# A change to a kernel

A Trainium2 kernel in Tile. Each change is traced through the code before it is run; then its result is given, and at the end why.

## The inputs

From the reference program:

~~~python
D_MODEL = 1024
BATCH = 1
SEQ = 256
DEPTH = 2
N_MIXERS = 2
A_CONFIGS = ((128, 1), (512, 4), (2048, 16))
A_GROUPS = len(A_CONFIGS)
A_HEADS = 16
A_HEAD_DIM = D_MODEL // A_HEADS
A_WIDTH = A_HEADS * A_HEAD_DIM
N_BUCKETS = 32
MAX_DISTANCE = 2048
B_HEADS = 4
B_DK = D_MODEL // 2 // B_HEADS
B_DV = D_MODEL // B_HEADS
B_QK = B_HEADS * B_DK
B_V = B_HEADS * B_DV
B_GATE_RANK = 16
B_TAU = 16.0
B_CHUNK = 64
B_IN = 2 * B_QK + B_V + B_GATE_RANK + B_V
D_FF = 2816
CONV_W = 3
EPS = 1e-6
NEG_INF = -1e30
N_A = (DEPTH + 1) // 2
N_B = DEPTH // 2
kernel_name = "hybrid_dilated_gla_convffn"
_drawn_inputs = setup_inputs
def setup_inputs(seed: int = 0) -> dict:
    key = jax.random.key(seed)
    ks = jax.random.split(key, 24)
    f32 = jnp.float32
    nrm = lambda k, shape, s: jax.random.normal(k, shape, f32) * s
    D = D_MODEL
    return {
        "x": nrm(ks[0], (BATCH, SEQ, D), 1.0),
        "c": nrm(ks[1], (BATCH, D), 1.0),
        "w_in_a": nrm(ks[2], (N_A, D, A_GROUPS * 3 * A_WIDTH), D ** -0.5),
        "w_out_a": nrm(ks[3], (N_A, A_WIDTH, D), A_WIDTH ** -0.5),
        "rel_bias": nrm(ks[4], (N_BUCKETS, A_GROUPS * A_HEADS), 0.5),
        "w_in_b": nrm(ks[5], (N_B, D, B_IN), D ** -0.5),
        "w_gate_b": nrm(ks[6], (N_B, B_GATE_RANK, B_QK), B_GATE_RANK ** -0.5),
        "b_gate_b": nrm(ks[7], (N_B, B_QK), 0.1),
        "gnorm_b": 1.0 + nrm(ks[8], (N_B, B_DV), 0.02),
        "w_out_b": nrm(ks[9], (N_B, B_V, D), B_V ** -0.5),
        "norm_mix": 1.0 + nrm(ks[10], (DEPTH, D), 0.02),
        "norm_ffn": 1.0 + nrm(ks[11], (DEPTH, D), 0.02),
        "w_ada": nrm(ks[12], (DEPTH, D, 6 * D), 0.5 * D ** -0.5),
        "b_ada": nrm(ks[13], (DEPTH, 6 * D), 0.02),
        "w_up": nrm(ks[14], (DEPTH, D, 2 * D_FF), D ** -0.5),
        "conv_w": nrm(ks[15], (DEPTH, CONV_W, 2 * D_FF), CONV_W ** -0.5),
        "conv_b": nrm(ks[16], (DEPTH, 2 * D_FF), 0.02),
        "w_down": nrm(ks[17], (DEPTH, D_FF, D), D_FF ** -0.5),
        "norm_final": 1.0 + nrm(ks[18], (D,), 0.02),
    }
def setup_inputs(seed=0):
    import zlib
    import numpy as np
    out = dict(_drawn_inputs(seed))
    spreads = {}
    factors = {'b_gate_b': 6.001,
     'gnorm_b': 8.0,
     'norm_mix': 6.756,
     'norm_ffn': 6.659,
     'conv_b': 6.834,
     'norm_final': 2.894}
    for name, (base, spread) in spreads.items():
        noise = np.random.default_rng([zlib.crc32(name.encode()), seed]).standard_normal(out[name].shape)
        drawn = base * np.exp(spread * noise) if base else spread * noise
        out[name] = __import__('jax').numpy.asarray(drawn.astype(out[name].dtype))
    for name, factor in factors.items():
        out[name] = (out[name] * factor).astype(out[name].dtype)
    return out
~~~

## The kernel

This version passes the check below. Parts that the changes do not touch are left out, as marked.

~~~python
import math
from contextlib import ExitStack, contextmanager
import numpy as np
import concourse.bass as bass
import concourse.tile as tile
from concourse import mybir
from concourse.masks import make_identity
from concourse._compat import with_exitstack
F32 = mybir.dt.float32
EXP_LN = "natural_log_exp_and_others"
F32R = mybir.dt.float32r
U32 = mybir.dt.uint32
AF = mybir.ActivationFunctionType
ALU = mybir.AluOpType
P = 128
D = 1024
T = 256
KT = D // P
E = 64
NPAIR = 8
NG = 3
FF = 2816
NFF = FF // P
NH_B = 4
CH = 64
EPS = 1e-6
NEG = -1e30
CONFIGS = ((128, 1), (512, 4), (2048, 16))
N_BUCKETS = 32
MAX_DISTANCE = 2048
ROWS = ((0, 512), (2, 128), (1, 128))
NROW = 768
KEYS = T + 2 * CH
C_BADA = 0
C_NMIX = C_BADA + 96
C_NFFN = C_NMIX + 16
C_NFIN = C_NFFN + 16
C_BG = C_NFIN + 8
C_GN = C_BG + 4
C_CW = C_GN + 2
C_CB = C_CW + 2 * 3 * 44
C_END = C_CB + 2 * 44
ADA_ORDER = [x for kt in range(KT) for x in ((0, kt), (1, kt))]
# ... lines 44 to 47 left out
def trunk(ctx: ExitStack, tc: tile.TileContext, I, out):
    nc = tc.nc
    PSUM = bass.MemoryType.PSUM
    const = ctx.enter_context(tc.tile_pool(name="const", bufs=1))
    state = ctx.enter_context(tc.tile_pool(name="state", bufs=1))
    wraw = ctx.enter_context(tc.tile_pool(name="wraw", bufs=4))
    wspl = ctx.enter_context(tc.tile_pool(name="wspl", bufs=3))
    tmp = ctx.enter_context(tc.tile_pool(name="tmp", bufs=3))
    psum = ctx.enter_context(tc.tile_pool(name="psum", bufs=2, space=PSUM))
    dram = ctx.enter_context(tc.tile_pool(name="dram", bufs=1, space=bass.MemoryType.DRAM))
    cycle = iter("pstspsts" * 1000)
    def bank(name="ps", tag=None):
        tag = tag or next(cycle)
        return psum.tile([P, 512], F32, tag=tag, name=name, bufs={"p": 2, "s": 4, "t": 2}[tag])
    mm = nc.tensor.matmul
    def exp_ln_after(last):
        with tc.issue_after(last.ins):
            nc.scalar.preload_act_table_set(EXP_LN)
    c_row = wspl.tile([P, 2048], F32, tag="whi", name="c_row")
    nc.scalar.dma_start(c_row[:1, :D], I["c"])
    x_all = state.tile([P, KT, T], F32, name="x_all")
    x = [x_all[:, kt, :] for kt in range(KT)]
    for i in range(2):
        nc.sync.dma_start(x_all[:, 4 * i : 4 * i + 4, :], I["xR"][:, 4 * i : 4 * i + 4, :])
    small = const.tile([P, C_END], F32, name="small")
    nc.scalar.dma_start(small[:, :C_CW], I["small"][:, :C_CW])
    tab = const.tile([33, 48], F32, name="tab")
    nc.scalar.dma_start(tab[:32, :], I["rel_bias"])
    nc.vector.memset(tab[32:33, :], 1.0)
    oh = wspl.tile([P, 2048], F32, tag="whi", name="oh")
    nc.scalar.dma_start(oh[:33, :NROW], I["onehot"])
    def col(at):
        return small[:, at : at + 1]
    ones_d = const.tile([P, P], F32, name="ones_d")
    nc.vector.memset(ones_d, 1.0 / D)
    eps = const.tile([P, 1], F32, name="eps")
    nc.vector.memset(eps, EPS)
    ident = const.tile([P, P], F32, name="ident")
    make_identity(nc, ident)
    one_b = const.tile([P, 32], F32, name="one_b")
    def scale_terms(sub):
        at = C_BADA + 24 * sub + 8
        b = small[:, at : at + 96].rearrange("p (l k) -> p l k", l=2)[:, :, 0:KT]
        g = small[:, (C_NMIX, C_NFFN)[sub] :][:, 0:16].rearrange("p (l k) -> p l k", l=2)
        return nc.vector.scalar_tensor_tensor(one_b[:, 16 * sub : 16 * sub + 16].rearrange("p (l k) -> p l k", l=2), b, 1.0, g,
                                              op0=ALU.add, op1=ALU.mult)
    c_bc = const.tile([P, D], F32, name="c_bc")
    for n in range(2):
        ps = bank("cb", "t")
        last_c = mm(ps, ones_d[:1, :], c_row[:1, 512 * n : 512 * n + 512], start=True, stop=True)
        silu = nc.scalar.activation(c_bc[:, 512 * n : 512 * n + 512], ps, AF.Silu, scale=float(D))
    mod = {}
    def ada_chunk(l, n, dmas=1):
        raw = wraw.tile([P, 2048], F32, tag="raw", name="ada_raw")
        for i in range(dmas):
            c = slice(2048 * i // dmas, 2048 * (i + 1) // dmas)
            nc.sync.dma_start(raw[:, c], I["w_ada"][l, n][:, c])
        for s in range(2):
            piece, kt = ADA_ORDER[2 * n + s]
            dot = tmp.tile([P, 1], F32, tag="dot", name="dot", bufs=4)
            w = raw[:, D * s : D * s + D]
            nc.vector.tensor_tensor_reduce(
                w, w, c_bc, op0=ALU.mult, op1=ALU.add, scale=1.0, scalar=0.0, accum_out=dot,
            )
            m = state.tile([P, 1], F32, tag=f"mod{l}{piece}{kt}", name="mod")
            b = col(C_BADA + 48 * l + 8 * piece + kt)
            if piece in (1, 4):
                g = col((C_NMIX if piece == 1 else C_NFFN) + 8 * l + kt)
                b1 = (16 if piece == 4 else 0) + 8 * l + kt
                last = nc.scalar.activation(m, dot, AF.Identity, scale=g, bias=one_b[:, b1 : b1 + 1])
            else:
                last = nc.scalar.activation(m, dot, AF.Identity, bias=b)
            mod[l, piece, kt] = m
        return last
    last_load, copied, last_lo = [None], [None], [None]
    def split(src, n, dmas=1, after=((), ()), late=(), low=()):
        raw = wraw.tile([P, 2048], F32, tag="raw", name="raw")
        for i in range(dmas):
            c = slice(n * i // dmas, n * (i + 1) // dmas)
            last_load[0] = nc.sync.dma_start(raw[:, c], src[:, c])
        hi = wspl.tile([P, 2048], F32R, tag="whi", name="whi")
        lo = wspl.tile([P, 2048], F32R, tag="wlo", name="wlo")
        for i in range(0, n, n // 2):
            c = slice(i, i + n // 2)
            with behind(*after[i > 0]):
                copied[0] = nc.scalar.copy(hi[:, c], raw[:, c])
        for i in range(0, n, n // 2):
            c = slice(i, i + n // 2)
            with behind(*(late if i else low)):
                last_lo[0] = nc.vector.tensor_tensor(lo[:, c], raw[:, c], hi[:, c].bitcast(F32), op=ALU.subtract)
        return hi, lo
    def mm3(ps, a, b, start, stop):
        mm(ps, a[0], b[0], start=start, stop=False)
        mm(ps, a[0], b[1], start=False, stop=False)
        return mm(ps, a[1], b[0], start=False, stop=stop)
    def hpart(name, dt, n=KT):
        return [state.tile([P, T], dt, tag=f"{name}{k}", name=name) for k in range(n)]
    norm_ops = []
    def rstd_of(squares, n=D, tag=None):
        ps = bank("ms", tag)
        for i, sq in enumerate(squares):
            a = mm(ps[:, :T], ones_d, sq, start=(i == 0), stop=(i == len(squares) - 1))
        ln = tmp.tile([P, T], F32, tag="ln", name="ln", bufs=2)
        nc.scalar.activation(ln, ps[:, :T], AF.Ln, bias=eps[:, 0:1], scale=D / n)
        r = tmp.tile([P, T], F32, tag="rstd", name="rstd", bufs=2)
        norm_ops[:] = a, nc.scalar.activation(r, ln, AF.Exp, scale=-0.5)
        return r
    sums = {}
    def add_square(kt):
        sq = tmp.tile([P, T], F32, tag="sq", name="sq")
        i = nc.scalar.activation(sq, x[kt], AF.Square)
        def add(part, other):
            acc = tmp.tile([P, T], F32, tag="sqacc", name="sqacc")
            last_sum[:] = [(nc.gpsimd if kt < 3 else nc.vector).tensor_tensor(acc, sums[part], other, op=ALU.add)]
            sums[part] = acc
        part = 2 if kt < 3 else kt // 7
        if kt in (0, 3, 7):
            sums[part] = sq
        else:
            add(part, sq)
        if kt == 5:
            add(0, sums[2])
            sixth[1:] = last_sum
        if kt < 6:
            squared[0] = i
    def shift(pool, columns):
        pad = pool.tile([P, columns], F32, tag=f"pad{len(pads)}", name="pad")
        pads.append(pad)
# ... lines 176 to 179 left out
    def by_residue(ap):
        return ap.rearrange("p (i r) -> p r i", r=4)
    def in_order(ap):
        return ap.rearrange("p (r i) -> p i r", r=4)
    def grouped(ap):
        return ap.rearrange("p (r i) -> p r i", r=4)
    def as_tokens(ap):
        return ap.rearrange("p (i r) -> p i r", r=4)
# ... lines 188 to 190 left out
    def behind(*those):
        with ExitStack() as st:
            for i in those:
                st.enter_context(tc.issue_after(i.ins))
            yield
    def normed(l, sub, r, kt):
        xr = tmp.tile([P, T], F32, tag="xr", name="xr")
        a, sh = mod[l, 3 * sub + 1, kt], mod[l, 3 * sub, kt]
        nc.vector.scalar_tensor_tensor(xr, x[kt], a[:, 0:1], r, op0=ALU.mult, op1=ALU.mult)
        hi, lo = h_hi[kt][:, :], h_lo[kt][:, :]
        i = nc.scalar.activation(hi, xr, AF.Identity, bias=sh[:, 0:1])
        j = nc.vector.scalar_tensor_tensor(
            lo, xr, sh[:, 0:1], hi.bitcast(F32), op0=ALU.add, op1=ALU.subtract
        )
        chain[kt] = chain[7] = i, j
        return h_hi[kt], h_lo[kt]
    def keep_warm(n):
        ps = bank("warm")
        for i in range(n):
            mm(ps[:, :P], ones_d, ones_d, start=True, stop=True)
    early_x = [state.tile([P, T + 16], F32, tag=f"ex{k}", name="early_x") for k in range(KT)]
    last_x, last_sum = [None, None], []
    def shift_columns(l, sub):
        with behind(*chain[7]):
            for kt in range(KT):
                nc.scalar.copy(early_x[kt][:, T : T + 1], mod[l, 3 * sub, kt])
    sixth = [None]
    def scale(l, sub, kt):
        i = nc.scalar.mul(early_x[kt][:, 0:T], x[kt], mod[l, 3 * sub + 1, kt][:, 0:1])
        if kt == 5:
            sixth[:1] = [i]
    def load_early(src):
        early = wraw.tile([P, 2048], F32, tag="raw", name="raw")
        nc.sync.dma_start(early[:, 0 : KT * P], src[:, 0 : KT * P])
        return early
    def all_normed(l, sub, tag, early):
        ps = bank("early", tag)
        def products(tiles):
            for kt in tiles:
                mm(ps[:, 0 : T + 1], early[:, P * kt : P * kt + P], early_x[kt][:, 0 : T + 1],
                   start=(kt == 0), stop=(kt == KT - 1))
        products(range(2))
        r = rstd_of([sums[0], sums[1]], tag="p")
        with behind(norm_ops[0]):
            products(range(2, KT))
        def whole(out):
            dot = tmp.tile([P, 1], F32, tag="dot", name="dot", bufs=4)
            nc.scalar.copy(dot, ps[:, T : T + 1])
            nc.vector.tensor_tensor(out, ps[:, 0:T], r, op=ALU.mult)
            nc.scalar.activation(out, out, AF.Identity, bias=dot[:, 0:1])
            return out
        return [normed(l, sub, r, kt) for kt in range(KT)], whole
    def residual(l, sub, kt, ps):
        g = mod[l, 3 * sub + 2, kt]
        with behind(*(last_sum if kt == 7 else ())):
            i = last_x[kt // 7] = nc.vector.scalar_tensor_tensor(x[kt], ps, g[:, 0:1], x[kt], op0=ALU.mult, op1=ALU.add)
        if kt < 6:
            squared[1] = i
    def parts(w, at, n=P):
        return w[0][:, at : at + n], w[1][:, at : at + n]
    rows_d = dram.tile([16, NROW], F32, name="rows_d")
    at_pool = tc.tile_pool(name="att", bufs=2)
    att = at_pool.__enter__()
    shift(att, 24)
    rows = att.tile([16, NROW], F32, tag="pt", name="rows")
    def load_bias(u):
        r, both = rows_d[:, :], []
        for hh in range(2):
            b = att.tile([P, KEYS + 2], F32, tag=f"bias{hh}", name="bias")
            at = r.offset + (2 * u + hh) * NROW
            for odd in range(2):
                own = slice(CH * odd, CH * odd + CH)
                nc.sync.dma_start(b[own, 2 * CH :], bass.AP(r.tensor, at + odd, [[4, CH], [1, T + 2]]))
                nc.sync.dma_start(b[own, 0 : 2 * CH].rearrange("p (g x) -> p g x", g=2),
                                  bass.AP(r.tensor, at + 512, [[1, CH], [P, 2], [1, CH]]))
            both.append(b[:, :])
        return both
    sq = wspl.tile([P, 2048], F32, tag="wlo", name="sq").rearrange("p (k t) -> p k t", k=KT)
    with behind(last_c):
        keep_warm(4)
    nc.vector.tensor_tensor(sq[:, 0:4, :], x_all[:, 0:4, :], x_all[:, 0:4, :], op=ALU.mult)
    with behind(silu):
        for i in (4, 6):
            last_sq = nc.scalar.activation(sq[:, i : i + 2, :], x_all[:, i : i + 2, :], AF.Square)
    for n in (0, 4):
        for m in (2, 1):
            last_add = nc.vector.tensor_tensor(sq[:, n : n + m, :], sq[:, n : n + m, :], sq[:, n + m : n + 2 * m, :], op=ALU.add)
        if n == 0:
            with behind(last_add):
                last_add = scale_terms(0)
    exp_ln_after(last_sq)
    r = rstd_of([sq[:, 0, :], sq[:, 4, :]])
    rows_ps, at = [], 0
    with behind(norm_ops[0]):
        keep_warm(3)
        for i, (g, n) in enumerate(ROWS):
            c = slice(at, at + n)
            ps = bank("rows", "tts"[i])[:16, 0:n]
            rows_ps.append((ps, c))
            mm(ps, tab[:, 16 * g : 16 * g + 16], oh[:33, c], start=True, stop=True)
            at += n
    first = norm_ops[1], last_add
    w0, h = [], []
    for kt in range(KT):
        with behind(*first):
            term = ada_chunk(0, kt, dmas=1 if kt else 2)
        h.append(normed(0, 0, r, kt))
        if kt:
            w0.append(split(I["w0"][kt], 15 * P))
        else:
            with behind(chain[0][1]):
                w0.append(split(I["w0"][kt], 15 * P, 2, after=((term,), (chain[0][0],))))
            with behind(copied[0]):
                for ps, c in rows_ps:
                    nc.scalar.copy(rows[:, c], ps)
            first = (last_lo[0],)
        if kt == 1:
            scale_terms(1)
    with tc.issue_after(last_load[0].ins):
        nc.sync.dma_start(rows_d, rows)
# ... lines 311 to 313 left out
    def next_ada():
        if rest:
            ada_chunk(*rest.pop(0))
    heads = [slice(E * hh, E * hh + E) for hh in range(2)]
    def scores(q, k):
        s = [bank("s", "s") for _ in range(4)]
        for h in range(2):
            n = T + 2 * h
            for i, (a, b) in enumerate(((0, 0), (1, 0), (0, 1))):
                for hh, e in enumerate(heads):
                    last = mm(s[2 * h + hh][:, 0:n], q[0][a][e, P * h : P * h + P], k[0][b][e, 0:n], start=(i == 0), stop=(i == 2))
        own_keys = [(h, g, hh, odd) for h in range(2) for g in (1, 2) for hh, odd in ((0, 0), (1, 1), (0, 1), (1, 0))]
        with behind(last):
            for h, g, hh, odd in own_keys:
                at = T + 2 * h + CH * (g - 1)
                e, to = heads[hh], slice(CH * odd, CH * odd + CH)
                own = slice(P * h + CH * odd, P * h + CH * odd + CH)
                last = mm(s[2 * h + hh][to, at : at + CH], q[g][e, own], k[g][e, own], start=True, stop=True)
        return s, last
    def probabilities(s, bias):
        m = tmp.tile([P, 16], F32, tag="m", name="m")
        normed_p = []
        prob = [att.tile([P, KEYS + 2], F32, tag="prob", name="prob", bufs=6) for _ in range(4)]
        for i in range(4):
            h, b = i // 2, bias[i % 2]
            n = KEYS + 2 * h
            back = bass.AP(b.tensor, b.offset + n - 1, [b.ap[0], [-1, n]])
            nc.vector.tensor_tensor_reduce(
                prob[i][:, 0:n], s[i][:, 0:n], back,
                op0=ALU.add, op1=ALU.max, scale=1.0, scalar=-3e38, accum_out=m[:, i : i + 1],
            )
        for h in range(2):
            rs, n = slice(2 * h, 2 * h + 2), KEYS + 2 * h
            nc.vector.tensor_scalar(m[:, 4:8][:, rs], m[:, 0:4][:, rs], -1.0, None, op0=ALU.mult)
            for i in (2 * h, 2 * h + 1):
                c = prob[i][:, 0:n]
                nc.scalar.activation(c, c, AF.Exp, bias=m[:, 4 + i : 5 + i], accum_out=m[:, 8 + i : 9 + i])
            nc.vector.reciprocal(m[:, 12:16][:, rs], m[:, 8:12][:, rs])
            for i in (2 * h, 2 * h + 1):
                f = m[:, 12 + i : 13 + i]
                pn = att.tile([P, KEYS], F32, tag="pn", name="pn", bufs=4)
                nc.vector.tensor_scalar(grouped(pn[:, 0:T]), by_residue(prob[i][:, 0:T]), f, None, op0=ALU.mult)
                nc.vector.tensor_scalar(pn[:, T:KEYS], prob[i][:, T + 2 * h : n], f, None, op0=ALU.mult)
                normed_p.append(pn)
        return normed_p, att.tile([P, 4, KEYS], F32, tag="pt", name="pt")
    def turn(tiles, normed_p, pt):
        for i in tiles:
            t = bank("t", "t")
            for j in range(3):
                c = slice(P * j, P * j + P)
                last = nc.tensor.transpose(t[:, c], normed_p[i][:, c], ident)
            (nc.vector.tensor_copy if i % 2 else nc.scalar.copy)(pt[:, i, :], t[:, 0:KEYS])
        return last
    def outputs(u, v, pt):
        po = bank("po", "t")
        for n in range(2):
            for hh, e in ((1, heads[1]), (0, heads[0])):
                mm(po[e, :T].rearrange("p (a b) -> p a b", a=2), v[n][:, e], pt[:, hh::2, P * n : P * n + P], start=(n == 0), stop=False)
        for r in range(4):
            for hh, e in enumerate(heads):
                at = P * (r % 2) + P + E * hh
                last = mm(po[e, CH * r : CH * r + CH], v[r // 2][:, at : at + E],
                   pt[:, r // 2 * 2 + hh, T + CH * (r % 2) : T + CH * (r % 2) + CH], start=False, stop=(r == 3))
        hi = att.tile([P, T], F32R, tag=f"ohi{u}", name="ohi", bufs=1)
        lo = att.tile([P, T], F32R, tag=f"olo{u}", name="olo", bufs=1)
        src, hv, lv = in_order(po[:, :T]), as_tokens(hi), as_tokens(lo)
        nc.scalar.copy(hv, src)
        nc.vector.tensor_tensor(lv, src, hv.bitcast(F32), op=ALU.subtract)
        o_hi.append(hi)
        o_lo.append(lo)
        return last
    last_q = [None]
    def evacuate(q, k, g, pq, pk):
        if g:
            last_q[0] = nc.scalar.mul(q[g], pq, 0.125)
            return nc.vector.tensor_copy(k[g], pk)
        qh, ql = q[0]
        nc.scalar.mul(qh, pq, 0.125)
        nc.vector.scalar_tensor_tensor(ql, pq, 0.125, qh.bitcast(F32), op0=ALU.mult, op1=ALU.subtract)
        pk = in_order(pk)
        kh, kl = (as_tokens(z[:, 0:T]) for z in k[0])
        nc.scalar.copy(kh, pk)
        return nc.vector.tensor_tensor(kl, pk, kh.bitcast(F32), op=ALU.subtract)
    def by_group(v, pv):
        copy = nc.scalar.copy
        top, low = slice(0, CH), slice(CH, P)
        copy(v[top, 0 : 2 * P], pv[top, 0 : 2 * P])
        copy(v[low, :].rearrange("p (g x) -> p g x", g=3)[:, ::2, :], pv[low, 0 : 3 * P].rearrange("p (g x) -> p g x", g=3)[:, ::2, :])
        copy(v[low, P : 2 * P], pv[top, 2 * P : 3 * P])
        copy(v[top, 2 * P : 3 * P], pv[low, P : 2 * P])
    def new_qk():
        q = [[att.tile([P, T], F32R, tag=f"q0{i}", name="q") for i in range(2)]]
        k = [[att.tile([P, T + 2], F32R, tag=f"k0{i}", name="k") for i in range(2)]]
        for z in k[0]:
            nc.gpsimd.memset(z[:, T:].bitcast(F32), 0.0)
        for g in (1, 2):
            q.append(att.tile([P, T], F32, tag=f"q{g}", name="q"))
            k.append(att.tile([P, T], F32, tag=f"k{g}", name="k"))
        return q, k
    def values(u, half, pv):
        with behind(*chain[7]):
            w = split(I["wv"][u - 1, half], 1536)
        for k4 in range(4):
            kt = 4 * half + k4
            wv = parts(w, 384 * k4, 384)
            for t in range(2):
                ht = [y[:, P * t : P * t + P] for y in h[kt]]
                end = mm3(pv[t][:, :384], ht, wv, kt == 0, kt == KT - 1)
        return end
    def queries(u, g, q, k, tag="p", after=()):
        w = split(I["wqk"][u - 2, g], 2048, after=(after, after))
        pqk = bank("pqk", tag)
        pq, pk = pqk[:, :T], pqk[:, T:]
        for kt in range(KT):
            s, e = kt == 0, kt == KT - 1
            mm3(pq, parts(w, 2 * P * kt), h[kt], s, False)
            end = mm3(pk, parts(w, 2 * P * kt + P), h[kt], False, e)
            if kt == 3:
                middle = end
        with behind(evacuate(q, k, g, pq, pk)):
            next_ada()
        return middle, end
    def by_groups(pv):
        v = [att.tile([P, NG * P], F32, tag=f"v{t}", name="v") for t in range(2)]
        for n in range(2):
            by_group(v[n], pv[n])
        return v
    def bias_of(u):
        with tc.issue_after(last_load[0].ins):
            return load_bias(u)
    b0 = [bank("pqk", tg) for tg in "ssspp"]
    pqk0 = [b[:, T * i : T * i + T] for b in b0[:3] for i in range(2)]
    pv = b0[3:]
    b1 = [bank("pqk", tg) for tg in "stt"]
    pqk1 = [b[:, T * i : T * i + T] for b in b1 for i in range(2)]
    for kt in range(KT):
        s, e = kt == 0, kt == KT - 1
        for i in range(2 * NG):
            mm3(pqk0[i], parts(w0[kt], P * i), h[kt], s and i % 2 == 0, e and i % 2 == 1)
        wv = parts(w0[kt], 6 * P, NG * P)
        for t in range(2):
            ht = [y[:, P * t : P * t + P] for y in h[kt]]
            mm3(pv[t][:, : NG * P], ht, wv, s, e)
        for i in range(2 * NG):
            mm3(pqk1[i], parts(w0[kt], 9 * P + P * i), h[kt], s and i % 2 == 0, e and i % 2 == 1)
    qk0, qk1 = new_qk(), new_qk()
    v = by_groups(pv)
    for qk, pqk, g in ((qk0, pqk0, 0), (qk1, pqk1, 0), (qk0, pqk0, 1), (qk0, pqk0, 2), (qk1, pqk1, 1), (qk1, pqk1, 2)):
        evacuate(*qk, g, pqk[2 * g], pqk[2 * g + 1])
    pv = [bank("pv", "p") for _ in range(2)]
    end = values(1, 0, pv)
    bias = bias_of(0)
    with behind(end):
        s, last = scores(*qk0)
    with behind(last):
        values(1, 1, pv)
    v0, v = v, by_groups(pv)
    before = probabilities(s, bias)
    qk = new_qk()
    with behind(last):
        end = queries(2, 0, *qk, tag="t", after=last_q)
    bias = bias_of(1)
    with behind(end[1]):
        turn((0, 1), *before)
        s, last = scores(*qk1)
    with behind(last):
        turn((2, 3), *before)
        outputs(0, v0, before[1])
    before = probabilities(s, bias)
    for u in range(2, NPAIR):
        if u > 2:
            bias = bias_of(u)
            qk = new_qk()
            with behind(last):
                queries(u, 0, *qk)
        middle, end = queries(u, 1, *qk)
        if u == 2:
            bias = bias_of(u)
            with tc.issue_after(last_load[0].ins):
                nc.sync.dma_start(x_all, I["xT"])
        with behind(middle):
            turn((0, 1), *before)
        with behind(end):
            turned = turn((2, 3), *before)
        queries(u, 2, *qk)
        pv = [bank("pv", "p") for _ in range(2)]
        end = values(u, 0, pv)
        if u < NPAIR - 1:
            end = values(u, 1, pv)
        with behind(end, turned):
            s, last = scores(*qk)
        with behind(last):
            last = outputs(u - 1, v, before[1])
        if u == NPAIR - 1:
            with behind(last):
                values(u, 1, pv)
        v = by_groups(pv)
        before = probabilities(s, bias)
    def between(n, kt):
        if (n, kt) == (0, 3):
            turn((0, 1), *before)
        elif (n, kt) == (0, 6):
            turn((2, 3), *before)
        elif (n, kt) == (1, 3):
            outputs(NPAIR - 1, v, before[1])
    def project(src, o_of, l, sub, between=None):
        ends = []
        shift_columns(l, 1)
        def tile_of(n):
            ps = [bank("py", ("sppt" if between else "ppst")[n])] * 2
            if n == 3:
                ps[1] = bank("py", "s")
            return split(src[n], 2048), ps
        def products(n, w, ps, order):
            for kt, i in order:
                with behind(*(ends[n - 2 :][:1] if (n, kt) == (2, 2) else ())):
                    e = mm3(ps[i][:, T * i : T * i + T], parts(w, 2 * P * kt + P * i), o_of(kt),
                            kt == 0 and (n == 3 or i == 0), kt == KT - 1 and (n == 3 or i == 1))
                if between and i == 1 and n < 2:
                    with behind(e):
                        between(n, kt)
            return e
        def leave(n, ps):
            for i in range(2):
                residual(l, sub, 2 * n + i, ps[i][:, T * i : T * i + T])
                add_square(2 * n + i)
                scale(l, 1, 2 * n + i)
        order = [(kt, i) for kt in range(KT) for i in range(2)]
        first = []
        if between:
            first = [tile_of(n) for n in range(2)]
            for n in range(2):
                products(n, *first[n], order[:-2])
        for n in range(4):
            w, ps = first[n] if n < len(first) else tile_of(n)
            if n == 3:
                order.sort(key=lambda x: x[1])
            ends.append(products(n, w, ps, order[-2:] if n < len(first) else order))
            if n == 3:
                early = load_early(I["w_up"][l, 0])
# ... lines 554 to 560 left out
    def ffn(l, early):
# ... lines 562 to 565 left out
        with tc.tile_pool(name=f"ffn{l}", bufs=2) as pool:
            shift(pool, 16)
            g_hi = [pool.tile([P, T], F32R, tag=f"ghi{i}", name="ghi", bufs=1) for i in range(NFF)]
            g_lo = [pool.tile([P, T], F32R, tag=f"glo{i}", name="glo", bufs=1) for i in range(NFF)]
            shift(pool, 8)
            level = {kt: [pool.tile([P, T], F32R, tag=f"lv{kt}{s}", name="lv", bufs=1) for s in range(2)] for kt in (6, 7)}
            for i in range(NFF):
# ... lines 573 to 577 left out
                if i == 0:
# ... lines 579 to 584 left out
                    with behind(*chain[5]):
                        pu = [whole(pool.tile([P, T], F32, tag="u", name="u")), pab[:, :T]]
# ... lines 587 to 598 left out
                for s in range(2):
                    f = i + NFF * s
                    cw = [col(C_CW + 132 * l + 44 * j + f) for j in range(3)]
                    r = pool.tile([P, T], F32, tag=f"r{s}", name="r")
# ... lines 603 to 609 left out
                sa = pool.tile([P, T], F32, tag="sa", name="sa")
                silu = nc.scalar.activation(sa, ab[0], AF.Silu)
                g32 = pool.tile([P, T], F32, tag="g32", name="g32")
# ... lines 613 to 643 left out
    gl_pool = tc.tile_pool(name="gla", bufs=1)
    gla = gl_pool.__enter__()
    def gt(shape, name, dt=F32, bufs=1, tag=None):
        return gla.tile(shape, dt, tag=tag or name, name=name, bufs=bufs)
# ... lines 648 to 652 left out
    PARTS = ((0, 1), (1, NH_B - 1))
# ... lines 654 to 665 left out
    def log_gates():
        with behind(*chain[5]):
            w_gl = split(I["w_glr"], 7 * 16 + P)
        ps = bank("glr", "t")
        for kt in range(KT):
            mm3(ps[:, :T], parts(w_gl, 16 * kt), h[kt], kt == 0, kt == KT - 1)
        glr = gt([16, T], "glr")
        glr_copy.append(nc.vector.tensor_copy(glr, ps[:16, :T]))
        shift(gla, 8)
        return [gates_of(*part, glr) for part in PARTS]
    def gates_of(first, n, glr):
        def new(name, tag, columns=n * T):
            return gt([P, columns], name, tag=f"{tag}{min(first, 1)}")
# ... lines 679 to 687 left out
        nc.scalar.activation(ea, ea, AF.Exp, scale=-1.0)
        nc.scalar.activation(ea, ea, AF.Ln, bias=1.0)
# ... lines 690 to 694 left out
        last = cs3[:, :, CH - 1 : CH]
# ... lines 696 to 699 left out
        nc.scalar.activation(e_d, dl, AF.Exp, scale=1.0 / 16)
        nc.scalar.activation(e_q, cs, AF.Exp, scale=-1.0 / 16)
        nc.scalar.activation(e_k, cs, AF.Exp, scale=1.0 / 16)
# ... lines 703 to 705 left out
    pv = [[bank("pv", tg) for _ in range(2)] for tg in "ps"]
# ... lines 707 to 742 left out
        part = min(hd, 1)
# ... lines 744 to 750 left out
        ps = bank("kdt", "t")
# ... lines 752 to 781 left out
    def output(hd, *state):
        normed_output(hd, products(hd, *state))
# ... lines 784 to 796 left out
    def normed_output(hd, po, after=()):
        sq = gt([P, 2 * T], "osq", bufs=1)
        nc.scalar.activation(sq, po, AF.Square)
        acc = gt([P, T], "oacc", bufs=1)
        nc.vector.tensor_tensor(acc, sq[:, 0:T], sq[:, T : 2 * T], op=ALU.add)
        with behind(*after):
            rr = rstd_of([acc], 256, "s")
        on = gt([P, 2, T], f"on{hd}")
        for et in range(2):
            nc.vector.scalar_tensor_tensor(on[:, et, :], po[:, T * et : T * et + T], col(C_GN + et), rr,
                                           op0=ALU.mult, op1=ALU.mult)
        o_n.append(on)
    r_g = []
    def level_tiles():
        tiles = []
        for tag in ("A0", "B0", "C0", "cs0"):
            tiles.append(gt([P, T], "lv", F32R, tag=tag))
            with behind(turned_keys[0]):
                nc.scalar.copy(tiles[-1], h[len(tiles) // 3][1 - len(tiles) % 2])
        return tiles[0:2], tiles[2:4]
# ... lines 817 to 820 left out
        for kt in range(KT):
# ... lines 822 to 868 left out
    ps = bank("ms")
    nc.vector.tensor_scalar(x[7], x[7], col(C_NFIN + 7), None, op0=ALU.mult)
    def turned(tiles):
        for kt in tiles:
            for t, own in enumerate(halves):
                i = nc.tensor.transpose(y_ps[t][kt // 4][:, P * (kt % 4) : P * (kt % 4) + P], x[kt][:, own], ident)
        return i
    def mean_square(parts):
        for part in parts:
            for t, own in enumerate(halves):
                i = mm(ps[:, 2 * t : 2 * t + 2], sums[part][:, own], ones_d[:, 0:2], start=(part == t == 0), stop=(part == t == 1))
        return i
    with behind(last_pd[0]):
        last = mean_square([0])
    with behind(last):
        last = turned(range(2))
    with behind(last):
        last = mean_square([1])
    with behind(last):
        turned(range(2, KT))
    ln = tmp.tile([P, 4], F32, tag="m", name="ln")
    nc.scalar.activation(ln, ps[:, 0:4], AF.Ln, bias=eps[:, 0:1])
    r = tmp.tile([P, 4], F32, tag="m", name="rstd")
    nc.scalar.activation(r, ln, AF.Exp, scale=-0.5)
    y = wspl.tile([P, 2048], F32, tag="whi", name="y")
    for half in range(2):
        for t, own in enumerate(halves):
            c = slice(512 * half, 512 * half + 512)
            d = y[:, D * t : D * t + D][:, c]
            if t:
                nc.vector.tensor_scalar(d, y_ps[t][half], r[:, 2:3], None, op0=ALU.mult)
            else:
                nc.scalar.mul(d, y_ps[t][half], r[:, 0:1])
            (nc.sync if t or not half else nc.scalar).dma_start(out[own, c], d)
def _bias_onehot():
    oh = np.zeros((33, NROW), np.float32)
    exact = N_BUCKETS // 2
    at = 0
    for g, size in ROWS:
        window, dilation = CONFIGS[g]
        dist = np.arange(512) - 255 if g == 0 else 4 * (np.arange(P) - 63)
        n = np.maximum(dist, exact).astype(np.float32)
        large = exact + (
            np.log(n / np.float32(exact)) / np.float32(math.log(MAX_DISTANCE / exact)) * np.float32(N_BUCKETS - exact)
        ).astype(np.int32)
        bucket = np.where(dist < exact, dist, np.minimum(large, N_BUCKETS - 1))
        ok = (dist >= 0) & (dist <= window) & (dist % dilation == 0) & (dist < T)
        for j in range(size):
            oh[bucket[j] if ok[j] else 32, at + j] = 1.0 if ok[j] else NEG
        at += size
    return oh
def _laid_out(a):
    A = {}
    def vec(v):
        return v.reshape(-1, P).T
    A["c"] = a["c"]
    A["small"] = np.concatenate(
        [vec(a[n]) for n in ("b_ada", "norm_mix", "norm_ffn", "norm_final", "b_gate_b", "gnorm_b", "conv_w", "conv_b")],
        axis=1,
    )
    xT = a["x"][0].T.reshape(KT, P, T).transpose(1, 0, 2)
    A["xT"], A["xR"] = xT, xT.reshape(P, KT, T // 4, 4).swapaxes(2, 3).reshape(P, KT, T)
    wa = a["w_ada"].reshape(2, D, 6, KT, P)
    wa = np.stack([wa[:, :, p, k, :] for p, k in ADA_ORDER], axis=1)
    A["w_ada"] = wa.reshape(2, 24, 2, D, P).transpose(0, 1, 4, 2, 3).reshape(2, 24, P, 2 * D)
    A["rel_bias"] = a["rel_bias"]
    A["onehot"] = _bias_onehot()
    w = a["w_in_a"][0].reshape(KT, P, NG, 3, NPAIR, P)
    qk = w[:, :, :, 0:2]
    A["w0"] = np.concatenate(
        [
            qk[:, :, :, :, 0].reshape(KT, P, 6 * P),
            w[:, :, :, 2, 0].reshape(KT, P, 3 * P),
            qk[:, :, :, :, 1].reshape(KT, P, 6 * P),
        ],
        axis=2,
    )
    A["wqk"] = qk[:, :, :, :, 2:].transpose(4, 2, 1, 0, 3, 5).reshape(6, NG, P, 2048)
    A["wv"] = w[:, :, :, 2, 1:].reshape(2, 4, P, NG, 7, P).transpose(4, 0, 2, 1, 3, 5).reshape(7, 2, P, 1536)
    def pairs(w):
        n = w.shape[1] // 256
        return w.reshape(KT, P, n, 256).transpose(2, 1, 0, 3).reshape(n, P, 2048)
    A["w_out_a"] = pairs(a["w_out_a"][0])
    A["w_out_b"] = pairs(a["w_out_b"][0])
    wu = a["w_up"].reshape(2, KT, P, 2, NFF, P)
    A["w_up"] = wu.transpose(0, 4, 2, 1, 3, 5).reshape(2, NFF, P, 2048).copy()
    A["w_up"][:, 0] = wu[..., 0, :].transpose(0, 2, 3, 1, 4).reshape(2, P, 2048)
    wd = a["w_down"].reshape(2, 2, 11, P, KT, P)
    A["w_down"] = wd.transpose(0, 4, 1, 3, 2, 5).reshape(2, KT, 2, P, 11 * P)
    wb = a["w_in_b"][0]
    wqk = wb[:, 0:1024].reshape(KT, P, 2, NH_B, P)
    A["w_qk_b"] = wqk.transpose(3, 1, 0, 2, 4).reshape(NH_B, P, 2048).copy()
    A["w_qk_b"][0] = wqk[:, :, :, 0].transpose(1, 2, 0, 3).reshape(P, 2048)
    A["w_v_b"] = wb[:, 1024:2048].reshape(4, 2, P, D).transpose(0, 2, 1, 3).reshape(4, P, 2 * D)
    A["w_glr"] = wb[:, 2048:2064].reshape(KT, P, 16).transpose(1, 0, 2).reshape(P, KT * 16)
    A["w_glr"] = np.pad(A["w_glr"], ((0, 0), (0, P - 16)))
    A["w_r_b"] = pairs(wb[:, 2064:])
    A["w_gate"] = a["w_gate_b"][0]
    s, t = np.arange(P)[:, None], np.arange(P)[None, :]
    A["causal"] = np.stack([(s // CH == t // CH) & (s <= t)] * 2, axis=1).astype(np.float32)
    return {k: np.ascontiguousarray(v) for k, v in A.items()}
def build(arrays):
    import concourse.bacc as bacc
    nc = bacc.Bacc("TRN2", target_bir_lowering=False, num_devices=1, dynamic_dma_scratch_size=4096)
    I = {
        k: nc.dram_tensor(f"in_{k}", v.shape, mybir.dt.from_np(v.dtype), kind="ExternalInput").ap()
        for k, v in arrays.items()
    }
    out = nc.dram_tensor("out_y", (T, D), F32, kind="ExternalOutput").ap()
    with tile.TileContext(nc, schedule_with_timeline_sim=True) as tc:
        trunk(tc, I, out)
    return nc
def kernel(**inputs):
    from concourse.bass_utils import run_bass_kernel_spmd
    arrays = _laid_out({k: np.asarray(v) for k, v in inputs.items()})
    nc = build(arrays)
    r = run_bass_kernel_spmd(nc, [{f"in_{k}": v for k, v in arrays.items()}], core_ids=[0])
    y = r.results[0]["out_y"]
    return np.ascontiguousarray(y.reshape(1, T, D))
~~~

## The check

Each version is built for the chip and then run in the instruction-level simulator with its race detector on. The run must end, and the outputs must be finite and agree with the reference within bounds. A version can fail by a data race, a semaphore race, a deadlock, NaN or inf, wrong values, a read of memory that it has not written, or a refusal by the build. The simulator fills memory that was never written with NaN and refuses most reads of bytes that still belong to an earlier tile. Tile gives a tile its slot at its first write; tiles of one tag take their slots in the order in which the code first writes them, while other ready work may be reordered; a deadlock over slots is found when the kernel is built.

## Change 1, to the kernel above

~~~diff
--- before.py
+++ after.py
@@ -65,6 +65,8 @@
             nc.scalar.preload_act_table_set(EXP_LN)
     c_row = wspl.tile([P, 2048], F32, tag="whi", name="c_row")
     nc.scalar.dma_start(c_row[:1, :D], I["c"])
+    c_col = const.tile([P, 2 * KT], F32, name="c_col")
+    nc.scalar.dma_start(c_col, I["c_col"])
     x_all = state.tile([P, KT, T], F32, name="x_all")
     x = [x_all[:, kt, :] for kt in range(KT)]
     for i in range(2):
@@ -91,24 +93,39 @@
         g = small[:, (C_NMIX, C_NFFN)[sub] :][:, 0:16].rearrange("p (l k) -> p l k", l=2)
         return nc.vector.scalar_tensor_tensor(one_b[:, 16 * sub : 16 * sub + 16].rearrange("p (l k) -> p l k", l=2), b, 1.0, g,
                                               op0=ALU.add, op1=ALU.mult)
+    def keep_warm(n):
+        ps = bank("warm")
+        for i in range(n):
+            mm(ps[:, :P], ones_d, ones_d, start=True, stop=True)
+    keep_warm(4)
     c_bc = const.tile([P, D], F32, name="c_bc")
     for n in range(2):
         ps = bank("cb", "t")
         last_c = mm(ps, ones_d[:1, :], c_row[:1, 512 * n : 512 * n + 512], start=True, stop=True)
         silu = nc.scalar.activation(c_bc[:, 512 * n : 512 * n + 512], ps, AF.Silu, scale=float(D))
+    silu_c = const.tile([P, 2 * KT], F32, name="silu_c")
+    silu = nc.scalar.activation(silu_c, c_col, AF.Silu)
     mod = {}
     def ada_chunk(l, n, dmas=1):
         raw = wraw.tile([P, 2048], F32, tag="raw", name="ada_raw")
         for i in range(dmas):
             c = slice(2048 * i // dmas, 2048 * (i + 1) // dmas)
             nc.sync.dma_start(raw[:, c], I["w_ada"][l, n][:, c])
+        if (l, n) == (0, 0):
+            ps = bank("mod", "p")
+            for i in range(2 * KT):
+                mm(ps[:, 2 * (i % 2) : 2 * (i % 2) + 2], raw[:, P * i : P * i + P], silu_c[:, i // 2 * 2 : i // 2 * 2 + 2],
+                   start=(i == 0), stop=(i == 2 * KT - 1))
         for s in range(2):
             piece, kt = ADA_ORDER[2 * n + s]
-            dot = tmp.tile([P, 1], F32, tag="dot", name="dot", bufs=4)
-            w = raw[:, D * s : D * s + D]
-            nc.vector.tensor_tensor_reduce(
-                w, w, c_bc, op0=ALU.mult, op1=ALU.add, scale=1.0, scalar=0.0, accum_out=dot,
-            )
+            if (l, n) == (0, 0):
+                dot = ps[:, 2 * s : 2 * s + 1]
+            else:
+                dot = tmp.tile([P, 1], F32, tag="dot", name="dot", bufs=4)
+                w = raw[:, D * s : D * s + D]
+                nc.vector.tensor_tensor_reduce(
+                    w, w, c_bc, op0=ALU.mult, op1=ALU.add, scale=1.0, scalar=0.0, accum_out=dot,
+                )
             m = state.tile([P, 1], F32, tag=f"mod{l}{piece}{kt}", name="mod")
             b = col(C_BADA + 48 * l + 8 * piece + kt)
             if piece in (1, 4):
@@ -204,10 +221,6 @@
         )
         chain[kt] = chain[7] = i, j
         return h_hi[kt], h_lo[kt]
-    def keep_warm(n):
-        ps = bank("warm")
-        for i in range(n):
-            mm(ps[:, :P], ones_d, ones_d, start=True, stop=True)
     early_x = [state.tile([P, T + 16], F32, tag=f"ex{k}", name="early_x") for k in range(KT)]
     last_x, last_sum = [None, None], []
     def shift_columns(l, sub):
@@ -272,14 +285,12 @@
     with behind(silu):
         for i in (4, 6):
             last_sq = nc.scalar.activation(sq[:, i : i + 2, :], x_all[:, i : i + 2, :], AF.Square)
-    for n in (0, 4):
-        for m in (2, 1):
-            last_add = nc.vector.tensor_tensor(sq[:, n : n + m, :], sq[:, n : n + m, :], sq[:, n + m : n + 2 * m, :], op=ALU.add)
-        if n == 0:
-            with behind(last_add):
-                last_add = scale_terms(0)
+    for m in (2, 1):
+        last_add = nc.vector.tensor_tensor(sq[:, 0:m, :], sq[:, 0:m, :], sq[:, m : 2 * m, :], op=ALU.add)
+    with behind(last_add):
+        scale_terms(0)
     exp_ln_after(last_sq)
-    r = rstd_of([sq[:, 0, :], sq[:, 4, :]])
+    r = rstd_of([sq[:, i, :] for i in (0, 4, 5, 6, 7)])
     rows_ps, at = [], 0
     with behind(norm_ops[0]):
         keep_warm(3)
@@ -289,11 +300,11 @@
             rows_ps.append((ps, c))
             mm(ps, tab[:, 16 * g : 16 * g + 16], oh[:33, c], start=True, stop=True)
             at += n
-    first = norm_ops[1], last_add
+    first = norm_ops[1:]
     w0, h = [], []
     for kt in range(KT):
         with behind(*first):
-            term = ada_chunk(0, kt, dmas=1 if kt else 2)
+            term = ada_chunk(0, kt, dmas=2 if kt < 2 else 1)
         h.append(normed(0, 0, r, kt))
         if kt:
             w0.append(split(I["w0"][kt], 15 * P))
@@ -330,9 +341,8 @@
                 own = slice(P * h + CH * odd, P * h + CH * odd + CH)
                 last = mm(s[2 * h + hh][to, at : at + CH], q[g][e, own], k[g][e, own], start=True, stop=True)
         return s, last
-    def probabilities(s, bias):
+    def maxima(s, bias):
         m = tmp.tile([P, 16], F32, tag="m", name="m")
-        normed_p = []
         prob = [att.tile([P, KEYS + 2], F32, tag="prob", name="prob", bufs=6) for _ in range(4)]
         for i in range(4):
             h, b = i // 2, bias[i % 2]
@@ -342,6 +352,9 @@
                 prob[i][:, 0:n], s[i][:, 0:n], back,
                 op0=ALU.add, op1=ALU.max, scale=1.0, scalar=-3e38, accum_out=m[:, i : i + 1],
             )
+        return prob, m
+    def probabilities(prob, m):
+        normed_p = []
         for h in range(2):
             rs, n = slice(2 * h, 2 * h + 2), KEYS + 2 * h
             nc.vector.tensor_scalar(m[:, 4:8][:, rs], m[:, 0:4][:, rs], -1.0, None, op0=ALU.mult)
@@ -358,7 +371,7 @@
         return normed_p, att.tile([P, 4, KEYS], F32, tag="pt", name="pt")
     def turn(tiles, normed_p, pt):
         for i in tiles:
-            t = bank("t", "t")
+            t = bank("t", "ttss"[i])
             for j in range(3):
                 c = slice(P * j, P * j + P)
                 last = nc.tensor.transpose(t[:, c], normed_p[i][:, c], ident)
@@ -394,8 +407,7 @@
         kh, kl = (as_tokens(z[:, 0:T]) for z in k[0])
         nc.scalar.copy(kh, pk)
         return nc.vector.tensor_tensor(kl, pk, kh.bitcast(F32), op=ALU.subtract)
-    def by_group(v, pv):
-        copy = nc.scalar.copy
+    def by_group(v, pv, copy):
         top, low = slice(0, CH), slice(CH, P)
         copy(v[top, 0 : 2 * P], pv[top, 0 : 2 * P])
         copy(v[low, :].rearrange("p (g x) -> p g x", g=3)[:, ::2, :], pv[low, 0 : 3 * P].rearrange("p (g x) -> p g x", g=3)[:, ::2, :])
@@ -433,10 +445,10 @@
         with behind(evacuate(q, k, g, pq, pk)):
             next_ada()
         return middle, end
-    def by_groups(pv):
+    def by_groups(pv, other=nc.scalar.copy):
         v = [att.tile([P, NG * P], F32, tag=f"v{t}", name="v") for t in range(2)]
         for n in range(2):
-            by_group(v[n], pv[n])
+            by_group(v[n], pv[n], (nc.scalar.copy, other)[n])
         return v
     def bias_of(u):
         with tc.issue_after(last_load[0].ins):
@@ -447,17 +459,17 @@
     b1 = [bank("pqk", tg) for tg in "stt"]
     pqk1 = [b[:, T * i : T * i + T] for b in b1 for i in range(2)]
     for kt in range(KT):
-        s, e = kt == 0, kt == KT - 1
-        for i in range(2 * NG):
-            mm3(pqk0[i], parts(w0[kt], P * i), h[kt], s and i % 2 == 0, e and i % 2 == 1)
-        wv = parts(w0[kt], 6 * P, NG * P)
-        for t in range(2):
-            ht = [y[:, P * t : P * t + P] for y in h[kt]]
-            mm3(pv[t][:, : NG * P], ht, wv, s, e)
-        for i in range(2 * NG):
-            mm3(pqk1[i], parts(w0[kt], 9 * P + P * i), h[kt], s and i % 2 == 0, e and i % 2 == 1)
+        whi, wlo = w0[kt]
+        hhi, hlo = h[kt]
+        for part, (w, y) in enumerate(((whi, hhi), (whi, hlo), (wlo, hhi))):
+            s, e = part == kt == 0, part == 2 and kt == KT - 1
+            for t in range(2):
+                mm(pv[t][:, : NG * P], y[:, P * t : P * t + P], w[:, 6 * P : 9 * P], start=s, stop=e)
+            for at, ps in ((0, pqk0), (9 * P, pqk1)):
+                for i in range(2 * NG):
+                    mm(ps[i], w[:, at + P * i : at + P * i + P], y, start=s and i % 2 == 0, stop=e and i % 2 == 1)
     qk0, qk1 = new_qk(), new_qk()
-    v = by_groups(pv)
+    v = by_groups(pv, nc.vector.tensor_copy)
     for qk, pqk, g in ((qk0, pqk0, 0), (qk1, pqk1, 0), (qk0, pqk0, 1), (qk0, pqk0, 2), (qk1, pqk1, 1), (qk1, pqk1, 2)):
         evacuate(*qk, g, pqk[2 * g], pqk[2 * g + 1])
     pv = [bank("pv", "p") for _ in range(2)]
@@ -468,25 +480,22 @@
     with behind(last):
         values(1, 1, pv)
     v0, v = v, by_groups(pv)
-    before = probabilities(s, bias)
+    before = probabilities(*maxima(s, bias))
     qk = new_qk()
     with behind(last):
         end = queries(2, 0, *qk, tag="t", after=last_q)
-    bias = bias_of(1)
+    bias1 = bias_of(1)
     with behind(end[1]):
-        turn((0, 1), *before)
         s, last = scores(*qk1)
-    with behind(last):
-        turn((2, 3), *before)
-        outputs(0, v0, before[1])
-    before = probabilities(s, bias)
+    raised = maxima(s, bias1)
     for u in range(2, NPAIR):
         if u > 2:
             bias = bias_of(u)
             qk = new_qk()
             with behind(last):
                 queries(u, 0, *qk)
-        middle, end = queries(u, 1, *qk)
+        with behind(last):
+            middle, end = queries(u, 1, *qk)
         if u == 2:
             bias = bias_of(u)
             with tc.issue_after(last_load[0].ins):
@@ -495,9 +504,18 @@
             turn((0, 1), *before)
         with behind(end):
             turned = turn((2, 3), *before)
-        queries(u, 2, *qk)
+        if u == 2:
+            turned_pt, before = before[1], probabilities(*raised)
+        middle, end = queries(u, 2, *qk)
+        if u == 2:
+            with behind(end):
+                outputs(0, v0, turned_pt)
+                turn((0, 1), *before)
         pv = [bank("pv", "p") for _ in range(2)]
         end = values(u, 0, pv)
+        if u == 2:
+            with behind(end):
+                turned = turn((2, 3), *before)
         if u < NPAIR - 1:
             end = values(u, 1, pv)
         with behind(end, turned):
@@ -508,7 +526,7 @@
             with behind(last):
                 values(u, 1, pv)
         v = by_groups(pv)
-        before = probabilities(s, bias)
+        before = probabilities(*maxima(s, bias))
     def between(n, kt):
         if (n, kt) == (0, 3):
             turn((0, 1), *before)
@@ -931,6 +949,8 @@
     wa = a["w_ada"].reshape(2, D, 6, KT, P)
     wa = np.stack([wa[:, :, p, k, :] for p, k in ADA_ORDER], axis=1)
     A["w_ada"] = wa.reshape(2, 24, 2, D, P).transpose(0, 1, 4, 2, 3).reshape(2, 24, P, 2 * D)
+    A["w_ada"][0, 0] = wa[0, :2].reshape(2, KT, P, P).transpose(2, 1, 0, 3).reshape(P, 2 * D)
+    A["c_col"] = np.repeat(vec(a["c"]), 2, axis=1)
     A["rel_bias"] = a["rel_bias"]
     A["onehot"] = _bias_onehot()
     w = a["w_in_a"][0].reshape(KT, P, NG, 3, NPAIR, P)
~~~

### Trace

1. The hunks, in order.
- New const tile `c_col` [128,16], loaded on the scalar DMA queue.
- `keep_warm` moves up and gets an extra call of 4. New `silu_c` [128,16]; `silu` now names its activation.
- `ada_chunk(0,0)` takes its dots from 16 matmuls into a bank of tag `p`.
- Square sums: five matmul terms instead of two. `first` becomes `norm_ops[1:]`, and chunk 1 loads with two DMAs.
- `probabilities` splits into `maxima` and the rest. `turn` takes tags `"ttss"[i]`.
- `by_group` gets a copy function, with VectorE for the second initial `v`.
- The first product loop is reordered by part.
- Unit 1's turn, softmax and unit 0's `outputs` move into the `u == 2` trip.
- Host: `w_ada[0,0]` relaid, `c_col` added.

2. Host layout. `vec(a["c"])` is [128,8], and repeating gives columns 2k, 2k+1 both equal to c[128k+p]. Is the write into `A["w_ada"][0, 0]` spoiled by aliasing? The earlier transpose to (2,24,P,2,D) has strides D·P and P on its last two axes, so they merge and `A["w_ada"]` may be a view of `wa`. The right side has axes (p,kt,s,m) with strides 128, 16384, 131072, 1. They do not merge, so its reshape is a copy made before the store. `np.stack` gives a writable array, and the lines after this one rebuild from `a`, not from the old `wa`. Values are right, and `ascontiguousarray` ends the view.

3. The matmuls. For i=0, `raw[:,0:128]` is W[p,m] of input tile 0, piece 0, against `silu_c[:,0:2]`, into columns 0:2. i=1 is piece 1, same input tile, into columns 2:4. i=7: input tile 3, s=1, `silu_c[:,6:8]`. i=15: input tile 7, `silu_c[:,14:16]`, stop. Only i=0 has `start=True`. Does i=1 add to stale data? The Trainium skill's PSUM page says the first matmul's flag clears the bits of the whole bank over the quadrants written. M=128 covers all four, so i=1 overwrites and later ones add. No other group shares this bank.

4. Scaling and readers. The old dot was sum of w times silu(c); the matmul gives the same, with `ones_d` taking no part. `dot = ps[:, 2*s : 2*s+1]` is column 0 or 2, both written. ScalarE may read PSUM. `ADA_ORDER[0:2]` is (0,0),(1,0), matching s. `c_bc` is still written for every other chunk. All operands are fp32 SBUF tiles, and both DMA halves of `raw` are traced before the matmuls.

5. Startup sums. m=2: tiles 0,1 += 2,3; m=1: tile 0 += 1. The list (0,4,5,6,7) adds the four untouched squares, which ScalarE writes. The total over 1024 features is complete, start at the first, stop at the fifth. `scale_terms(0)` is no longer named in `first`; does chunk 0 read `one_b` unordered? It is a tile operand, so the write-read dependency remains; only a queue-order edge left.

6. Activation tables. `silu` no longer names the `c_bc` activations, so they can fall after the `EXP_LN` preload. The Trainium skill says a back-end pass places a load before every activation needing one. That would cost a switch, not a value.

7. Early PSUM slots. Untagged calls were warm p, ms s, warm t; now warm p, warm s, ms t, warm s. Tag t: cb, cb, ms, rows, rows, then the two of `b1`. cb leaves with its Silu, ms with Ln, rows with the copies behind `copied[0]`. Tag s: warm, warm, rows, then four. Tag p: warm, mod, then `pv` two; mod leaves after its two activations. In code order each slot is free before its next taker. `keep_warm` reads `ones_d`, memset above it.

8. Product loop. Pairs are (whi,hhi),(whi,hlo),(wlo,hhi), the same three products as `mm3` for both operand orders. kt=0 part 0: `pv` start; `pqk` start for even i only, and odd i writes columns 256:512 with cleared bits. Middle trips: all False. kt=7 part 2: stop for `pv` and odd i. First writes inside tag s remain b0[0..2], b1[0]. Nothing is counted twice.

9. VectorE copies for `v[1]`. `copy(v[low, P:2P], pv[top, 2P:3P])` moves partitions 0-63 to 64-127. It has one input, PSUM to SBUF fp32, so the two-SBUF-input quadrant hang on the skill's VectorE page cannot involve it. `pv[0]` and `pv[1]` are different banks, so ScalarE and VectorE do not collide there.

10. `raised`. `prob` has 6 slots: unit 0 takes 4, unit 1 needs 4. Does it starve? `probabilities` of unit 0 is traced first and frees each `prob` with its `pn` writes; `pn` has 4 slots, so none waits for a turn. Then `maxima` of unit 1 finishes and frees the four s banks. The names are right: `raised` uses `bias1`, and `m` has 3 slots. The third bias pair takes unit 0's slot.

11. u=2 trip. turn(0,1) in t,t; turn(2,3) in s,s, after unit 1's scores banks are freed by step 10. Then unit 1's `pn` takes the turned slots. `turned_pt` keeps unit 0's pt; unit 1's pt takes the slot of `rows`, whose DMA is traced long before. `outputs(0, v0, turned_pt)` follows, so the later third `v` finds v0 released. Unit 1's first turn follows, then `values` with its second turn between the two halves, scores of 2 behind `turned`, and `outputs(1, v, before[1])` with unit 1's pair. All PE edges point to earlier-traced instructions.

12. u=3 and u=7. `new_qk` takes unit 1's slots, released by its scores. `maxima` feeds `probabilities` directly. In `project`, `py` holds one s and one p; turn(2,3) needs two s of the three left, turn(0,1) two t, `outputs` one t. That fits.

13. The rotated `cycle` also reaches the closing `bank("ms")` and any hidden untagged call. The tags of `y_ps` are left out, as are `ffn` and `states`, so whether they collide is not decidable here. On the printed part, `ps` leaves with Ln after `mean_square([1])`, and the second half of the transposes may wait for that. Space grows by 128 bytes of data in const; no sum is needed.

14. Weighing: no printed line reads unwritten bytes, miscounts a group or makes a slot cycle. The riskiest new access is the read of `ps[:, 2:3]`, closed by the single start at i=0 and the dependency through the tile. The remaining doubt is the shifted tag cycle in unseen code. The forecast is a pass.

Verdict before the run: it passes the check (chance of passing: 84 in 100).

### Result

The version passed the check.

## Why change 1 passed

A near version deadlocked:

~~~text
DeadlockException: Deadlock detected!
Tile k_916 (needed by I-918, InstMemset from kernel.py::420) is waiting for a slot of tag 'k00' of pool 'att' (bufs=2); all of that tag's slots are held by k_722, k_732.
Tile k_917 (needed by I-919, InstMemset from kernel.py::420) is waiting for a slot of tag 'k01' of pool 'att' (bufs=2); all of that tag's slots are held by k_723, k_733.
Tile ada_raw_242 (needed by I-243, InstDMACopy from kernel.py::113) is waiting for a slot of tag 'raw' of pool 'wraw' (bufs=4); all of that tag's slots are held by ada_raw_178, ada_raw_218, raw_206, raw_233.
[cut]
~~~

From that version to this one:

~~~diff
--- before.py
+++ after.py
@@ -113,5 +113,5 @@
             nc.sync.dma_start(raw[:, c], I["w_ada"][l, n][:, c])
         if (l, n) == (0, 0):
-            ps = bank("mod", "t")
+            ps = bank("mod", "p")
             for i in range(2 * KT):
                 mm(ps[:, 2 * (i % 2) : 2 * (i % 2) + 2], raw[:, P * i : P * i + P], silu_c[:, i // 2 * 2 : i // 2 * 2 + 2],
~~~

The tightest place is the PSUM bank for the first modulation terms: `ps = bank("mod", "p")`. Tag `p` has two slots, and before this call only the first warm-up bank has used one, so `mod` gets a slot at once. Its two activations free it before the two `pv` banks need the slots.

Tag `t` also has two slots. Its users in code order are cb, cb, ms, then two `rows` banks. In the near version `mod` comes next. The `rows` banks are freed only by `nc.scalar.copy(rows[:, c], ps)`, issued behind `copied[0]`. That copy stands behind `chain[0][0]`, and the first half of the split behind `term`; both need values computed from `mod`. So `mod` waits for `rows` and `rows` waits for `mod`, on any schedule.

The message fits. `ada_raw_178` (likely chunk 0) is never released, so `ada_raw_242` finds all four `raw` slots held. `k_722` and `k_732` stay held, so `k_916` cannot start. The printed part does not name the PSUM tile, so that link is likely, though the only differing line is the tag. The slot rule comes from the stated check; the ordering comes from the code.

On a chip. No chip run of this version is shown, and a pass in the simulator leaves that open.

The trace in hindsight. The forecast was right. Step 7 decided it: it listed tag `t` as cb, cb, ms, rows, rows, put `mod` in tag `p`, and noted that `rows` leaves "with the copies behind `copied[0]`". It did not follow that edge back to `term` and `chain[0][0]`, which is what makes the tag critical. Step 14 then ranked the read of `ps[:, 2:3]` as riskiest, while the slot choice was the narrower margin. Two side remarks are false. Step 1 says that unit 1's turn moves into the `u == 2` trip: it was already there, and what moves in is unit 0's turn, with unit 1's softmax and unit 0's `outputs`. Step 5 says that `scale_terms(0)` is no longer named in `first`: in the old loop the adds for n = 4 overwrote `last_add`, so `first` named the last of those adds, and the queue-order edge that left was from that add. Neither touches the verdict. Step 13 rested on left-out lines about `y_ps` and guessed at a wait of the transposes; the pass settles that the rotated tags cause no build deadlock. Step 6's possible extra table load costs time only, and its place is not shown by the run.

To carry over. When a new PSUM tile joins a shared tag, list that tag's users in code order and follow what frees the current holders, including `behind` edges; if every slot is held by a tile whose freeing instruction depends on the new tile's result, the build deadlocks.
